# A change to a kernel

A Trainium2 kernel in raw Bass. Each change is traced through the code before it is run; then its result is given, and at the end why.

## The inputs

From the reference program:

~~~python
D_MODEL = 1024
BATCH = 1
SEQ = 256
DEPTH = 2
HEAD_DIM = 64
A_HEADS = 4
A_WIDTH = A_HEADS * HEAD_DIM
B_WIDTH = 256
SHORT_CONV = 3
C_WIDTH = 256
CONF_CONV = 31
D_Q_HEADS = 8
D_KV_HEADS = 2
D_GROUP = D_Q_HEADS // D_KV_HEADS
D_WIDTH = D_Q_HEADS * HEAD_DIM
D_KV_WIDTH = D_KV_HEADS * HEAD_DIM
WINDOW = 128
Q_BLOCK = 128
N_BRANCH = 4
REL_BUCKETS = 32
REL_MAX_DIST = 128
PLE_DIM = 256
D_FF = 2816
EPS = 1e-6
NEG_INF = -1e30
A_QKV_END = 3 * A_WIDTH
A_F_END = A_QKV_END + A_HEADS
B_END = A_F_END + 3 * B_WIDTH
C_END = B_END + 2 * C_WIDTH
D_END = C_END + D_WIDTH + 2 * D_KV_WIDTH
N_IN = D_END + N_BRANCH * D_MODEL
kernel_name = 'hybrid_gated_parallel_mixer'
_drawn_inputs = setup_inputs
def setup_inputs(seed: int = 0) -> dict:
    key = jax.random.key(seed)
    ks = iter(jax.random.split(key, 48))
    def nrm(shape, scale):
        return scale * jax.random.normal(next(ks), shape, jnp.float32)
    def gain(shape):
        return 1.0 + nrm(shape, 0.05)
    D, F = D_MODEL, D_FF
    return {
        'x': nrm((BATCH, SEQ, D), 1.0),
        'p': nrm((DEPTH, BATCH, SEQ, PLE_DIM), 1.0),
        'ffn1_norm_pre': gain((DEPTH, D)),
        'ffn1_w_gu': nrm((DEPTH, D, 2 * F), D ** -0.5),
        'ffn1_w_down': nrm((DEPTH, F, D), F ** -0.5),
        'ffn1_norm_post': gain((DEPTH, D)),
        'mix_norm_pre': gain((DEPTH, D)),
        'w_in': nrm((DEPTH, D, N_IN), D ** -0.5),
        'b_forget': 3.0 + nrm((DEPTH, A_HEADS), 1.0),
        'b_gate': nrm((DEPTH, N_BRANCH * D), 0.1),
        'conv_short': nrm((DEPTH, SHORT_CONV, B_WIDTH), SHORT_CONV ** -0.5),
        'conv_dw': nrm((DEPTH, CONF_CONV, C_WIDTH), CONF_CONV ** -0.5),
        'conv_dw_bias': nrm((DEPTH, C_WIDTH), 0.02),
        'conv_ln_gain': gain((DEPTH, C_WIDTH)),
        'conv_ln_bias': nrm((DEPTH, C_WIDTH), 0.02),
        'attn_sinks': nrm((DEPTH, D_Q_HEADS), 0.5),
        'rel_bias': nrm((REL_BUCKETS, D_Q_HEADS), 0.5),
        'w_br_a': nrm((DEPTH, A_WIDTH, D), A_WIDTH ** -0.5),
        'w_br_b': nrm((DEPTH, B_WIDTH, D), B_WIDTH ** -0.5),
        'w_br_c': nrm((DEPTH, C_WIDTH, D), C_WIDTH ** -0.5),
        'w_br_d': nrm((DEPTH, D_WIDTH, D), D_WIDTH ** -0.5),
        'w_o': nrm((DEPTH, D, D), D ** -0.5),
        'mix_norm_post': gain((DEPTH, D)),
        'ffn2_norm_pre': gain((DEPTH, D)),
        'ffn2_w_gu': nrm((DEPTH, D, 2 * F), D ** -0.5),
        'ffn2_w_down': nrm((DEPTH, F, D), F ** -0.5),
        'ffn2_norm_post': gain((DEPTH, D)),
        'ple_norm_gate': gain((DEPTH, D)),
        'w_ple_gate': nrm((DEPTH, D, D), D ** -0.5),
        'w_ple': nrm((DEPTH, PLE_DIM, D), PLE_DIM ** -0.5),
        'ple_norm_post': gain((DEPTH, D)),
    }
def setup_inputs(seed=0):
    import zlib
    import numpy as np
    out = dict(_drawn_inputs(seed))
    spreads = {}
    factors = {'conv_dw_bias': 2.863, 'conv_ln_bias': 6.015, 'attn_sinks': 8.0, 'ple_norm_gate': 6.13}
    for name, (base, spread) in spreads.items():
        noise = np.random.default_rng([zlib.crc32(name.encode()), seed]).standard_normal(out[name].shape)
        drawn = base * np.exp(spread * noise) if base else spread * noise
        out[name] = __import__('jax').numpy.asarray(drawn.astype(out[name].dtype))
    for name, factor in factors.items():
        out[name] = (out[name] * factor).astype(out[name].dtype)
    return out
~~~

## The kernel

This version passes the check below. Parts that the changes do not touch are left out, as marked.

~~~python
import math
from contextlib import ExitStack
import numpy as np
import concourse.bass as bass
from concourse import mybir
F32 = mybir.dt.float32
F32R = mybir.dt.float32r
ALU = mybir.AluOpType
ACT = mybir.ActivationFunctionType
AX = mybir.AxisListType
D = 1024
SEQ = 256
DEPTH = 2
DFF = 2816
TOK = SEQ // 128
KT = D // 128
HD = 64
AH, DH, DG = 4, 8, 4
CW = 256
KC, KS = 31, 3
EPS = 1e-6
NEG = -1e30
BUCKETS, MAXDIST, WINDOW = 32, 128, 128
# ... lines 24 to 28 left out
HEAD_COLS = 2820
HEAD_CHUNKS = 6
# ... lines 31 to 33 left out
FFN_UNITS = 3 * NCH
U_FFN1 = 0
U_HEAD = U_FFN1 + FFN_UNITS
U_GATE1 = U_HEAD + 2 * HEAD_CHUNKS
U_BR_B = U_GATE1 + 8
# ... lines 39 to 41 left out
U_BR_C = U_BR_D + 2
U_WO = U_BR_C + 1
U_FFN2 = U_WO + 4
U_PLE = U_FFN2 + FFN_UNITS
U_PGATE = U_PLE + 1
UNITS = U_PGATE + 4
# ... lines 48 to 51 left out
def bucket(dist):
    exact = BUCKETS // 2
    if dist < exact:
        return dist
    return min(exact + int(math.log(dist / exact) / math.log(MAXDIST / exact) * (BUCKETS - exact)), BUCKETS - 1)
# ... lines 57 to 60 left out
    for first, g in ((U_GATE1, 0), (U_GATE2, 4)):
# ... lines 62 to 64 left out
def event_families():
    turns = [f"{e}_{t}{half}" for e in range(5) for t in range(TOK) for half in range(2)]
# ... lines 67 to 72 stand in the diff
        "br": [x for x in quarters if x[-1] != "3"], "gb": quarters,
        "add": [f"{i}_{q}" for i in (1, 2) for q in range(4)],
        "merged_": [str(q) for q in range(4)],
# ... lines 76 to 91 stand in the diff
    def sem(self, name):
        name = self.places[name][0] if name in self.places else name
        if name not in self.sems:
# ... lines 95 to 105 stand in the diff
        ev = Events(nc, stack)
        sem = ev.sem
        def sb(name, shape, dt=F32):
            return stack.enter_context(nc.sbuf_tensor(name, shape, dt))
# ... lines 110 to 113 left out
        hg = sb("hg", [128, TOK, D])
        xhi = sb("xhi", [128, KT, SEQ], F32R)
        xlo = sb("xlo", [128, KT, SEQ], F32R)
        yhi = sb("yhi", [128, 8, SEQ], F32R)
        ylo = sb("ylo", [128, 8, SEQ], F32R)
        proj = sb("proj", [128, TOK, HEAD_COLS])
        gates = sb("gates", [128, TOK, 2 * D])
        gbias = sb("gbias", [128, 2, 512])
        gpre = sb("gpre", [128, D])
        gpost = sb("gpost", [128, D])
        qz = sb("qz", [128, DH, SEQ])
        kz = sb("kz", [128, 2, SEQ])
        S = sb("S", [128, 2, 1024])
# ... lines 127 to 129 left out
        bandD = sb("bandD", [128, DH, SEQ])
# ... lines 131 to 134 left out
        lnp = sb("lnp", [128, 2, CW])
# ... lines 136 to 142 stand in the diff
        upad = proj[:, :, C_BG:C_BG + SEQ + KS - 1]
        gpad = proj[:, :, C_QD:C_QD + SEQ + KC - 1]
# ... lines 145 to 155 stand in the diff
        def rs(s, t): return st[:, 32 + 2 * s + t:33 + 2 * s + t]
        def ve(s, t): return st[:, 144 + t:145 + t]
        N_PRE = {0: 3, 1: 4, 3: 5, 4: 6}
# ... lines 159 to 191 left out
        def two(bank, k=2):
            return ps[:, bank, :].rearrange("p (k n) -> p k n", k=k)
        def wide(bank):
            return ps[:, bank:bank + 2, :].rearrange("p a b -> p (a b)")
# ... lines 196 to 198 left out
        FB = {0: 4, 1: 4, 2: 4}
        FB[1] = 0
# ... lines 201 to 208 left out
        def _(sp):
            def bc(dst, src, name):
                return sp.dma_start(dst, src.to_broadcast([128, dst.shape[-1]])).then_inc(sem(name), 16)
# ... lines 212 to 215 left out
            with sp.Fori(0, DEPTH) as L:
# ... lines 217 to 240 left out
                def down(u, w, r0, base=None):
                    v = slot(u, 2)
                    load(u, v[:, 0, :], w[L, bass.ds(r0, 128), :], v[:, 1, :], w[L, bass.ds(r0 + 128, 128), :], base)
                def ffn(b, f, extra):
                    wg, wd = A[f"ffn{f}_w_gu"], A[f"ffn{f}_w_down"]
                    gate_up(b, wg, 0, 0)
                    extra(0)
                    gate_up(b + 1, wg, 1, 0)
                    gate_up(b + 2, wg, 0, 256)
                    gate_up(b + 3, wg, 1, 256)
                    extra(1)
                    down(b + 4, wd, 0)
                    with sp.Fori(2, NCH) as j:
                        Uj = sp.snap(U0 + j * 3)
                        c0 = sp.snap(j * 256)
                        r0 = sp.snap(j * 256 - 256)
                        gate_up(b - 1, wg, 0, c0, Uj)
                        gate_up(b, wg, 1, c0, Uj)
                        down(b + 1, wd, r0, Uj)
                    down(b + FFN_UNITS - 1, wd, DFF - 256)
                def small(dst, src):
                    sp.dma_start(dst, src).then_inc(sem("small"), 16)
                def extra1(i):
                    if i == 0:
# ... lines 265 to 270 stand in the diff
                    small(lnp[:, 0, :], A["conv_ln_gain"][bass.ds(L, 1), :].to_broadcast([128, CW]))
# ... lines 272 to 278 stand in the diff
                    n = min(512, HEAD_COLS - 512 * c)
# ... lines 280 to 287 stand in the diff
                for g in range(8):
# ... lines 289 to 298 left out
                for i in range(4):
# ... lines 300 to 315 stand in the diff
                sp.dma_start(out[0, t * 128:(t + 1) * 128, :], h[:, t, :]).then_inc(sem("out"), 16)
# ... lines 317 to 328 stand in the diff
                R0 = act.snap(L * (UNITS // RING * UNIT_INCS))
                H0 = act.snap(L * NCH)
                def after(name):
                    ev.wait(act, name, L, L1)
                def used(u):
                    act.wait_ge(sem("unit_used"), U0 + (u + 1 + RING))
                def hi(u, n=512):
                    act.wait_ge(sem(f"raw{u % RING}"), R0 + UNIT_INCS * (u // RING + 1))
                    act.wait_ge(sem("unit_used"), U0 + (u + 1))
                    s, d = (v[:, u % RING, :].rearrange("p (k n) -> p k n", k=4)[:, :, 0:n] for v in (raw, whi))
                    act.activation(d, s, ACT.Copy).then_inc(sem("hi_ready"), 1)
# ... lines 340 to 343 left out
                def mean_square(dst, src, width, junk, name):
                    act.activation(junk, src, ACT.Square, scale=width ** -0.5, accum_out=dst)\
                       .then_inc(sem(name), 1)
                def copy(dst, src, wait, name, scale=1.0):
                    after(wait)
                    act.activation(dst, src, ACT.Copy, scale=scale).then_inc(sem(name), 1)
                def transposed(e, t):
# ... lines 351 to 367 stand in the diff
# ... lines 368 to 370 left out
                        act.activation(silu[:, tok, :], ps[:, tok, 0:256], ACT.Silu,
                                       scale=rs(N_PRE[e], tok)).then_inc(sem(f"silu{f}_{tok}"), 1)
# ... lines 373 to 379 stand in the diff
# ... lines 380 to 399 left out
                    for t in range(TOK):
# ... lines 401 to 407 stand in the diff
# ... lines 408 to 428 left out
                def sigmoid_gates(first_chunk, i):
                    act.wait_ge(sem("gate_pre"), act.snap(L * 16) + (2 * first_chunk + 4))
                    act.activation(gates[:, :, (i % 2) * D:(i % 2 + 1) * D], gates[:, :, (i % 2) * D:(i % 2 + 1) * D],
                                   ACT.Sigmoid).then_inc(sem(f"sig{i}"), 1)
                hi(0)
# ... lines 434 to 444 stand in the diff
                        n = min(512, HEAD_COLS - 512 * c)
# ... lines 446 to 456 left out
                        act.activation(zt[:, 1], zt[:, 0], ACT.Abs).then_inc(sem("zabs"), 1)
                        after("zabs")
                        act.activation(zt[:, 1], zt[:, 1], ACT.Exp, scale=-1.0).then_inc(sem("zexp"), 1)
                        after("zexp")
                        act.activation(zt[:, 1], zt[:, 1], ACT.Ln, bias=1.0).then_inc(sem("zln"), 1)
# ... lines 462 to 530 left out
                    if u == 64:
                        copy(yhi[:, Y[2]:Y[2] + 2, :], two(7), "t6", "ych")
# ... lines 533 to 543 stand in the diff
                    after("pd") if t == 0 else used(U_PLE)
                    mean_square(ms(N_PLE, t), wide(PB[t]), D, gates[:, t, 0:D], f"ms{N_PLE}_{t}")
                for t in range(TOK):
                    after(f"rs{N_PRE[4]}_{t}")
                    after("gd") if t == 0 else used(UNITS - 1)
                    act.activation(gates[:, t, D:2 * D], wide(GB[t]), ACT.Sigmoid,
                                   scale=rs(N_PRE[4], t)).then_inc(sem(f"pg_{t}"), 1)
        @block.vector
        def _(dve):
            dve.memset(st[:, 0:40], 0.0).then_inc(sem("lo_ready"), RING)
            dve.memset(st[:, 40:80], 0.0).then_inc(sem("unit_used"), RING)
# ... lines 555 to 579 stand in the diff
                U0 = dve.snap(L * UNITS)
                H0 = dve.snap(L * NCH)
                def after(name):
                    ev.wait(dve, name, L, L1)
                def used(u):
                    dve.wait_ge(sem("unit_used"), U0 + (u + 1 + RING))
                def lo(u, n=512, Uj=None):
                    dve.wait_ge(sem("hi_ready"), (U0 if Uj is None else Uj) + (u + 1))
                    d, a, b = (v[:, u % RING, :].rearrange("p (k n) -> p k n", k=4)[:, :, 0:n]
                               for v in (wlo, raw, whi))
                    dve.tensor_tensor(d, a, b, ALU.subtract).then_inc(sem("lo_ready"), 1)
# ... lines 591 to 593 left out
                def transposed(e, t):
                    for half in range(2):
                        k, q = slice(4 * half, 4 * half + 4), slice(t * 128, (t + 1) * 128)
                        minus(xlo[:, k, q], two(TB[e][t][half], 4), xhi[:, k, q],
                              f"xhi{e}_{t}{half}", f"xlo{e}_{t}{half}")
# ... lines 599 to 623 stand in the diff
                        dve.scalar_tensor_tensor(out=hact[:, tok, :], in0=ps[:, tok, 256:512],
                                                 scalar=rs(N_PRE[e], tok), in1=silu[:, tok, :],
                                                 op0=ALU.mult, op1=ALU.mult).then_inc(sem(f"hact{f}_{tok}"), 1)
                    def hidden(j, buf):
# ... lines 628 to 634 stand in the diff
# ... lines 635 to 652 left out
                    for t in range(TOK):
# ... lines 654 to 660 stand in the diff
# ... lines 661 to 676 left out
                    dve.tensor_tensor(sexp[:, c["buf"], 0:n], sk, sums(p)[:, 0:n], ALU.subtract)
# ... lines 678 to 684 left out
                        dve.tensor_tensor(sums(p)[:, 0:n], sums(p)[:, 0:n], sexp[:, c["buf"], 0:n], ALU.add)\
# ... lines 686 to 708 left out
                def branch(i, u, gate_slot, bank):
                    after(f"sig{i}")
                    for q in range(4):
# ... lines 712 to 717 left out
                        if i == 3:
                            after(f"add2_{q}")
                            after(f"gb{i}_{q}")
                            dve.tensor_tensor(m, m, g, ALU.add).then_inc(sem(f"merged_{q}"), 1)
# ... lines 722 to 724 left out
# ... lines 725 to 737 stand in the diff
# ... lines 738 to 745 left out
                    if u == 37:
                        for t in range(TOK):
                            after(f"proj1_{t}")
                        dve.tensor_tensor(zt[:, 0], proj[:, :, C_F:C_F + AH],
                                          bfs[:, :].unsqueeze(1).to_broadcast([128, TOK, AH]), ALU.add)\
# ... lines 751 to 756 stand in the diff
# ... lines 757 to 778 left out
                    if u == 48:
# ... lines 780 to 788 left out
# ... lines 789 to 794 stand in the diff
# ... lines 795 to 819 left out
                        dve.tensor_reduce(st[:, 146:148], two(6), AX.X, ALU.add).then_inc(sem("lnsum"), 1)
                        after("lnsum")
                        dve.tensor_scalar(st[:, 148:150], st[:, 146:148], -1.0 / CW, None, ALU.mult)\
                           .then_inc(sem("lnmean"), 1)
# ... lines 824 to 834 left out
                    if u == 65:
# ... lines 836 to 846 stand in the diff
                    after(f"rs{N_PLE}_{t}")
                    dve.scalar_tensor_tensor(out=gates[:, t, 0:D], in0=wide(PB[t]), scalar=rs(N_PLE, t),
                                             in1=gpost[:, :], op0=ALU.mult, op1=ALU.mult).then_inc(sem(f"pn_{t}"), 1)
                for t in range(TOK):
# ... lines 851 to 855 left out
                    dve.tensor_tensor(h[:, t, :], h[:, t, :], gates[:, t, 0:D], ALU.add).then_inc(sem(f"h3_{t}"), 1)
        @block.gpsimd
# ... lines 858 to 869 stand in the diff
# ... lines 870 to 873 left out
            select(cstc[:, 0:1], ALU.is_ge, 0.0, -AH, [[0, 1]], 1).then_inc(sem("c_c"), 1)
            select(cstc[:, 1:2], ALU.is_ge, 0.0, AH - 1, [[0, 1]], -1).then_inc(sem("c_c"), 1)
            select(cstc[:, 2:6], ALU.not_equal, 1.0, 0, [[-1, AH]], 1).then_inc(sem("c_c"), 1)
            pool.wait_ge(sem("c_c"), 5)
# ... lines 878 to 895 stand in the diff
                    n, w = len(PIECE[p]["heads"]), 128 * PIECE[p]["nk"]
                    tt(v, v, sums(p)[:, 0:n].unsqueeze(2).to_broadcast([128, n, w]), ALU.mult, f"pn_{p}")
                def add_branch(i, gate_slot):
                    for q in range(4):
# ... lines 900 to 902 left out
# ... lines 903 to 910 stand in the diff
# ... lines 911 to 923 left out
# ... lines 924 to 933 stand in the diff
            with pe.Fori(0, DEPTH) as L:
                L1 = pe.snap(L + 1)
# ... lines 936 to 938 left out
                def after(name):
                    ev.wait(pe, name, L, L1)
                def split(u, Uj=None):
                    pe.wait_ge(sem("lo_ready"), (U0 if Uj is None else Uj) + (u + 1 + RING))
# ... lines 943 to 952 left out
                def unit_cols(u, half, t, bank, n=512):
                    q = slice(t * 128, (t + 1) * 128)
                    for k in range(4):
                        kt = 4 * half + k
                        w = slice(512 * k, 512 * k + n)
# ... lines 958 to 967 stand in the diff
                                ins = mm3([ps[:, bank + n, :]], xh[:, kt0 + k, q], xl[:, kt0 + k, q],
                                          [whi[:, sl, w[n]]], [wlo[:, sl, w[n]]], False, True)
                                if 2 * t + n < 3:
                                    ins.then_inc(sem(f"br{quarter}_{2 * t + n}"), 1)
                            return ins
                        ins = mm3([ps[:, bank + n, :] for n in range(2)], xh[:, kt0 + k, q], xl[:, kt0 + k, q],
                                  [whi[:, sl, x] for x in w], [wlo[:, sl, x] for x in w],
                                  first and k == 0, last and k == 1)
                    return ins
                def done(ins):
                    ins.then_inc(sem("unit_used"), 1)
# ... lines 979 to 981 left out
                def turn(e, t, src, waits, bank_waits):
                    for half in range(2):
                        after(waits[half])
                        if bank_waits:
                            after(bank_waits[half])
                        for k in range(4):
                            c = 512 * half + 128 * k
# ... lines 989 to 995 stand in the diff
# ... lines 996 to 1006 left out
                    def hidden(j):
                        for t in range(TOK):
                            pe.wait_ge(sem(f"hact{f}_{t}"), j)
                        for k in range(2):
# ... lines 1011 to 1018 stand in the diff
                            split(b + half)
                            ins = unit_cols(b + half, half, t, t)
                            if t == 1:
# ... lines 1022 to 1027 stand in the diff
                    pe.wait_ge(sem(f"htlo{f}"), H0 + 1)
# ... lines 1029 to 1044 left out
                    hidden(H0 + NCH - 1)
# ... lines 1046 to 1059 stand in the diff
                    v = ps_view(p)
                    q = slice(128 * c["qb"], 128 * c["qb"] + 128)
                    keys = slice(0, 128 * c["nk"])
# ... lines 1063 to 1094 left out
                        ins.then_inc(sem(name), 1)
# ... lines 1096 to 1115 stand in the diff
                                ins.then_inc(sem(f"head{c}"), 1)
                        done(ins)
                    elif u < U_BR_B or U_GATE2 <= u < U_BR_D:
                        g, half = ((u - U_GATE1) // 2, (u - U_GATE1) % 2) if u < U_BR_B else \
# ... lines 1120 to 1243 left out
                    if u == 63:
                        after("lnm")
# ... lines 1246 to 1263 stand in the diff
                ffn(U_FFN2, 2, 3, p_turn)
                split(U_PLE)
# ... lines 1266 to 1272 stand in the diff
                    else:
                        done(ins)
                    turn_hg(4, t)
                for i in range(4):
                    u = U_PGATE + i
# ... lines 1278 to 1284 stand in the diff
                            ins.then_inc(sem("gd"), 1)
# ... lines 1286 to 1304 left out
~~~

## The check

Each version is built for the chip and then run in the instruction-level simulator with its race detector on. The run must end, and the outputs must be finite and agree with the reference within bounds. A version can fail by a data race, a semaphore race, a deadlock, NaN or inf, wrong values, a read of memory that it has not written, or a refusal by the build. The simulator fills memory that was never written with NaN and refuses most reads of bytes that still belong to an earlier tile. The race detector takes semaphore waits and drains, with what follows from them, as order. Queue order serves between TensorE's matmuls and transposes, except in the row-tile case below; on another engine it does not order a compute instruction's write after an earlier compute instruction's read, whatever the distance. It also counts as data races, when nothing orders them, two engines on one PSUM bank and 32-partition quadrant, reads included; two matmuls from different row tiles of one tiling mode into one bank and quadrant; and two Pool instructions in which different Q7 cores both read or both write the same 16 partitions, the cores being counted from each operand's start partition. A wait on an engine's compute instruction covers its earlier compute instructions. Most reads of SBUF or PSUM bytes last written under another tensor's name are refused, padding included.

## Change 1, to the kernel above

~~~diff
--- before.py
+++ after.py
@@ -67,6 +67,7 @@
     norms = [f"{n}_{t}" for n in NORMS for t in range(TOK)]
     quarters = [f"{i}_{q}" for i in range(4) for q in range(4)]
     rounds = [f"{p}_{r}" for p in PIECES for r in range(ROUNDS[p])]
+    ends = [f"{s}_{t}" for s in range(3) for t in range(TOK)]
     fam = {
         "xt": turns, "xhi": turns, "xlo": turns,
         "ms": norms, "ve": norms, "rs": norms,
@@ -76,16 +77,27 @@
         "proj": [f"{c}_{t}" for c in range(HEAD_CHUNKS) for t in range(TOK)],
         "head": [str(c) for c in range(HEAD_CHUNKS)],
         "gate": [str(g) for g in range(8)],
-        "h": [f"{i}_{t}" for i in range(3) for t in range(TOK)],
-        "n": [f"{i}_{t}" for i in range(3) for t in range(TOK)],
-        "hg": [f"{e}_{t}" for e in (0, 1, 3, 4) for t in range(TOK)],
+        "h": ends, "n": ends, "tm": ends, "tg": ends, "hp": ends,
+        "hg": [f"{e}_{t}{half}" for e in (0, 1, 3, 4) for t in range(TOK) for half in range(2)],
         "tp_": rounds, "te_": rounds,
     }
     for kind in ("sc_", "sm_", "ma_", "nm_", "ex_", "rc_", "pn_", "pv_", "yh_", "yl_"):
         fam[kind] = PIECES
     for kind in ("mb_", "sx_", "sa_"):
         fam[kind] = PIECES[2:]
-    return {kind + x: (kind, n + 1, len(xs)) for kind, xs in fam.items() for n, x in enumerate(xs)}
+    fam["gg"] = ["0", "1", "2"]
+    places = {kind + x: (kind, n + 1, len(xs)) for kind, xs in fam.items() for n, x in enumerate(xs)}
+    for chain, names in {
+        "forget_terms": ["zabs", "zexp", "zln"],
+        "layer_norm": ["lnsum", "lnmean", "xc0", "xc1", "lng0", "lng1"],
+        "branch_products": ["cgxb", "glu", "lny", "lnm"],
+        "queries": ["qA", "qD0", "qD1"],
+        "keys": ["kA", "kD"],
+        "gains_halved": ["gh0", "gh2"],
+        "cb_copies": ["uT", "bgT"],
+    }.items():
+        places.update({x: (chain, n + 1, len(names)) for n, x in enumerate(names)})
+    return places
 class Events:
     def __init__(self, nc, stack):
         self.nc, self.stack, self.sems, self.places = nc, stack, {}, event_families()
@@ -95,11 +107,12 @@
             self.sems[name] = self.stack.enter_context(self.nc.semaphore(name))
         return self.sems[name]
     def wait(self, eng, name, L, L1):
-        if name in self.places:
-            _, place, n = self.places[name]
-            eng.wait_ge(self.sem(name), eng.snap(L * n) + place)
-        else:
-            eng.wait_ge(self.sem(name), L1)
+        eng.wait_ge(self.sem(name), self.count(eng, name, L, L1))
+    def count(self, eng, name, L, L1):
+        if name not in self.places:
+            return L1
+        _, place, n = self.places[name]
+        return eng.snap(L * n) + place
 def build(nc, A, out):
     stack = ExitStack()
     with stack:
@@ -136,7 +149,7 @@
         bfs = sb("bfs", [128, AH])
         snk = sb("snk", [128, DH])
         st = sb("st", [128, 160])
-        epsc = sb("epsc", [128, 8])
+        epsc = sb("epsc", [128, 12])
         relT = sb("relT", [DH, BUCKETS])
         acc = proj[:, :, C_QA:C_QA + SEQ]
         bgT = proj[:, :, C_KA:C_KA + SEQ]
@@ -145,11 +158,13 @@
         decL = hg[:, 1, :].rearrange("p (h q) -> p h q", h=AH)
         decR = PT[:, 2:4, :].rearrange("p a b -> p (a b)")
         cwrow = PT[0:35, 0:2, :].rearrange("p a b -> p (a b)")
-        pin = gates[:, :, D:D + CW]
+        pin = proj[:, :, 0:CW]
+        tmp = gates[:, :, 0:D]
+        hpre = gates[:, :, D:2 * D]
         silu = S[:, 0, 0:512].rearrange("p (t n) -> p t n", t=TOK)
         hact = S[:, 1, 0:512].rearrange("p (t n) -> p t n", t=TOK)
         kdup = hg[:, 0, 0:512].rearrange("p (t g r d) -> p t g r d", t=TOK, g=2, r=2)
-        relrow = S[0:DH, 0, 0:512]
+        relrow = bandD[0:DH, 0:2, :].rearrange("p a b -> p (a b)")
         relscr = nc.dram_tensor("rel_scratch", (DH, 128, 512), F32, kind="Internal").ap()
         ps = stack.enter_context(nc.psum_tensor("ps", [128, 8, 512], F32))
         def ms(s, t): return st[:, 2 * s + t:2 * s + t + 1]
@@ -265,6 +280,9 @@
                         bc(gpre[:, :], A["ffn1_norm_pre"][bass.ds(L, 1), :], "gpre0")
                         return
                     bc(gpost[:, :], A["ffn1_norm_post"][bass.ds(L, 1), :], "gpost0")
+                    sp.wait_ge(sem("relscr"), 16)
+                    sp.dma_start(bandD[:, :, :], bass.AP(relscr.tensor, 127, [[511, 128], [128 * 512, DH], [1, SEQ]]))\
+                      .then_inc(sem("band"), 16)
                     small(cwrow[0:KC, :], A["conv_dw"][L, :, :])
                     small(cwrow[KC:KC + KS, :], A["conv_short"][L, :, :])
                     small(cwrow[34:35, :], A["conv_dw_bias"][bass.ds(L, 1), :])
@@ -272,7 +290,7 @@
                     small(lnp[:, 1, :], A["conv_ln_bias"][bass.ds(L, 1), :].to_broadcast([128, CW]))
                     small(bfs[:, :], A["b_forget"][bass.ds(L, 1), :].to_broadcast([128, AH]))
                     small(snk[:, :], A["attn_sinks"][bass.ds(L, 1), :].to_broadcast([128, DH]))
-                    ev.wait(sp, "hg0_1", L, L1)
+                    ev.wait(sp, "hg0_11", L, L1)
                     bc(gpre[:, :], A["mix_norm_pre"][bass.ds(L, 1), :], "gpre1")
                 ffn(U_FFN1, 1, extra1)
                 for c in range(HEAD_CHUNKS):
@@ -280,8 +298,9 @@
                     cols(U_HEAD + 2 * c, A["w_in"], 0, 512 * c, n)
                     cols(U_HEAD + 2 * c + 1, A["w_in"], 512, 512 * c, n)
                     if c == 2:
-                        ev.wait(sp, "hg1_1", L, L1)
+                        ev.wait(sp, "h0_1", L, L1)
                         bc(gpost[:, :], A["mix_norm_post"][bass.ds(L, 1), :], "gpost1")
+                        ev.wait(sp, "hg1_11", L, L1)
                         bc(gpre[:, :], A["ffn2_norm_pre"][bass.ds(L, 1), :], "gpre3")
                         gate_bias(sp, L, 0)
                         gate_bias(sp, L, 1)
@@ -300,16 +319,17 @@
                     rows(U_WO + i, A["w_o"], 256 * i)
                 def extra2(i):
                     if i == 1:
-                        ev.wait(sp, "hg3_1", L, L1)
+                        ev.wait(sp, "h1_1", L, L1)
+                        bc(gpost[:, :], A["ffn2_norm_post"][bass.ds(L, 1), :], "gpost2")
+                        ev.wait(sp, "hg3_11", L, L1)
+                        bc(gpre[:, :], A["ple_norm_gate"][bass.ds(L, 1), :], "gpre4")
                         sp.dma_start(pin, A["p"][L, 0, :, :].rearrange("(t p) n -> p t n", p=128))\
                           .then_inc(sem("p_in"), 16)
-                        bc(gpost[:, :], A["ffn2_norm_post"][bass.ds(L, 1), :], "gpost2")
-                        bc(gpre[:, :], A["ple_norm_gate"][bass.ds(L, 1), :], "gpre4")
                 ffn(U_FFN2, 2, extra2)
                 rows(U_PLE, A["w_ple"], 0)
                 for i in range(4):
                     rows(U_PGATE + i, A["w_ple_gate"], 256 * i)
-                ev.wait(sp, "hg4_1", L, L1)
+                ev.wait(sp, "h2_1", L, L1)
                 bc(gpost[:, :], A["ple_norm_post"][bass.ds(L, 1), :], "gpost3")
             for t in range(TOK):
                 sp.wait_ge(sem(f"h3_{t}"), DEPTH + 1)
@@ -317,12 +337,6 @@
             sp.wait_ge(sem("out"), 16 * TOK)
         @block.scalar
         def _(act):
-            act.wait_ge(sem("relrow"), 1)
-            act.dma_start(relscr[:, :, :], relrow.unsqueeze(1).to_broadcast([DH, 128, 512])).then_inc(sem("relscr"), 16)
-            act.wait_ge(sem("relscr"), 16)
-            for hh in range(DH):
-                act.dma_start(bandD[:, hh, :], bass.AP(relscr.tensor, hh * 128 * 512 + 127, [[511, 128], [1, SEQ]]))\
-                   .then_inc(sem("band"), 16)
             with act.Fori(0, DEPTH) as L:
                 L1 = act.snap(L + 1)
                 U0 = act.snap(L * UNITS)
@@ -351,17 +365,24 @@
                     for half in range(2):
                         copy(xhi[:, 4 * half:4 * half + 4, t * 128:(t + 1) * 128], two(TB[e][t][half], 4),
                              f"xt{e}_{t}{half}", f"xhi{e}_{t}{half}")
-                def pre_stats(e, hname):
+                def pre_stats(e, t, hname):
+                    after(f"{hname}_{t}")
+                    mean_square(ms(N_PRE[e], t), h[:, t, :], D, gates[:, t, 0:D], f"ms{N_PRE[e]}_{t}")
+                def boundary(s, e, nxt):
+                    after(f"f{s}_0")
+                    mean_square(ms(s, 0), wide(FB[s]), D, hg[:, 0, :], f"ms{s}_0")
+                    hi(nxt + 1)
+                    transposed(e, 0)
+                    used(nxt - 1)
+                    mean_square(ms(s, 1), wide(FB[s] + 2), D, hg[:, 1, :], f"ms{s}_1")
                     for t in range(TOK):
-                        after(f"{hname}_{t}")
-                        mean_square(ms(N_PRE[e], t), h[:, t, :], D, gates[:, t, 0:D], f"ms{N_PRE[e]}_{t}")
-                def boundary(s, e, last):
-                    for t in range(TOK):
-                        after(f"f{s}_0") if t == 0 else used(last)
-                        mean_square(ms(s, t), wide(FB[s] + 2 * t), D, hg[:, t, :], f"ms{s}_{t}")
-                    for t in range(TOK):
-                        transposed(e, t)
-                    pre_stats(e, f"h{s}")
+                        after(f"n{s}_{t}")
+                        act.activation(tmp[:, t, :], wide(FB[s] + 2 * t), ACT.Copy, scale=rs(s, t))\
+                           .then_inc(sem(f"tm{s}_{t}"), 1)
+                    transposed(e, 1)
+                    pre_stats(e, 0, f"h{s}")
+                    hi(nxt + 2)
+                    pre_stats(e, 1, f"h{s}")
                 def ffn(b, f, e):
                     def gate(tok, j, u=None, Uj=None):
                         if tok == 0:
@@ -373,7 +394,6 @@
                     def hidden(j, buf):
                         act.wait_ge(sem(f"ht{f}"), j)
                         act.activation(yhi[:, 2 * buf:2 * buf + 2, :], two(2), ACT.Copy).then_inc(sem(f"hthi{f}"), 1)
-                    hi(b + 2)
                     hi(b + 3)
                     for t in range(TOK):
                         after(f"rs{N_PRE[e]}_{t}")
@@ -401,7 +421,6 @@
                         gate(t, H0 + NCH, b + 30)
                     hi(b + 33)
                     hidden(H0 + NCH, 1)
-                    hi(b + 34)
                 def exps(p):
                     c = PIECE[p]
                     v = s_view(p)
@@ -434,11 +453,13 @@
                 hi(1)
                 for t in range(TOK):
                     transposed(0, t)
-                pre_stats(0, "h3")
+                for t in range(TOK):
+                    pre_stats(0, t, "h3")
+                hi(2)
                 ffn(U_FFN1, 1, 0)
-                boundary(0, 1, U_HEAD - 1)
+                boundary(0, 1, U_HEAD)
                 for u in range(U_HEAD, U_WO + 4):
-                    if u + 2 < U_WO + 6:
+                    if U_HEAD < u < U_WO + 3:
                         hi(u + 2, HEAD_COLS - 5 * 512 if u + 2 in (U_GATE1 - 2, U_GATE1 - 1) else 512)
                     if U_HEAD <= u < U_GATE1 and (u - U_HEAD) % 2:
                         c = (u - U_HEAD) // 2
@@ -533,11 +554,11 @@
                     if u == 65:
                         for t in range(TOK):
                             transposed(2, t)
-                boundary(1, 3, U_FFN2 - 1)
+                boundary(1, 3, U_FFN2)
                 ffn(U_FFN2, 2, 3)
                 copy(yhi[:, 4:6, :], two(3), "tp", "ph")
-                boundary(2, 4, U_PLE - 1)
-                for u in range(U_PGATE + 1, UNITS):
+                boundary(2, 4, U_PLE)
+                for u in range(U_PGATE + 2, UNITS):
                     hi(u)
                 for t in range(TOK):
                     after(f"ms{N_PRE[4]}_{t}")
@@ -555,25 +576,9 @@
             dve.memset(st[:, 80:160], 0.0)
             dve.memset(lf[:, :, :, :], 0.0).then_inc(sem("lf0"), 1)
             dve.memset(qz[:, :, :], 0.0).then_inc(sem("qz0"), 1)
-            dve.memset(relrow, NEG).then_inc(sem("rel0"), 1)
-            dve.wait_ge(sem("rel0"), 1)
-            dve.wait_ge(sem("rel_in"), 16)
-            lo_d = 0
-            while lo_d < WINDOW:
-                hi_d = lo_d
-                while hi_d < WINDOW and bucket(hi_d) == bucket(lo_d):
-                    hi_d += 1
-                b = bucket(lo_d)
-                ins = dve.tensor_copy(relrow[:, 256 - hi_d:256 - lo_d],
-                                      relT[:, b:b + 1].to_broadcast([DH, hi_d - lo_d]))
-                lo_d = hi_d
-            ins.then_inc(sem("relrow"), 1)
             dve.wait_ge(sem("x_in"), 16 * TOK)
             for t in range(TOK):
                 dve.memset(zt[:, t], 0.0).then_inc(sem(f"h3_{t}"), 1)
-            dve.wait_ge(sem("relscr"), 16)
-            dve.wait_ge(sem("band"), 16 * DH)
-            dve.wait_ge(sem("masks"), 1)
             with dve.Fori(0, DEPTH) as L:
                 L1 = dve.snap(L + 1)
                 L16 = dve.snap(L * 16 + 16)
@@ -599,25 +604,24 @@
                 def premult(e, t, hname):
                     dve.wait_ge(sem(f"gpre{e}"), L16)
                     after(f"{hname}_{t}")
-                    dve.tensor_tensor(hg[:, t, :], h[:, t, :], gpre[:, :], ALU.mult).then_inc(sem(f"hg{e}_{t}"), 1)
-                def post1(s, t):
-                    dve.wait_ge(sem(f"gpost{s}"), L16)
-                    after(f"rs{s}_{t}")
-                    dve.scalar_tensor_tensor(out=hg[:, t, :], in0=wide(FB[s] + 2 * t), scalar=rs(s, t),
-                                             in1=gpost[:, :], op0=ALU.mult, op1=ALU.mult).then_inc(sem(f"n{s}_{t}"), 1)
-                def post2(s, t):
-                    after(f"n{s}_{t}")
-                    dve.scalar_tensor_tensor(out=h[:, t, :], in0=hg[:, t, :], scalar=1.0 if s == 1 else 0.5,
-                                             in1=h[:, t, :], op0=ALU.mult, op1=ALU.add).then_inc(sem(f"h{s}_{t}"), 1)
-                def boundary(s, e):
-                    post1(s, 0)
-                    post2(s, 0)
-                    premult(e, 0, f"h{s}")
-                    post1(s, 1)
-                    transposed(e, 0)
-                    post2(s, 1)
-                    premult(e, 1, f"h{s}")
-                    transposed(e, 1)
+                    for half in range(2):
+                        c = slice(512 * half, 512 * half + 512)
+                        dve.tensor_tensor(hg[:, t, c], h[:, t, c], gpre[:, c], ALU.mult)\
+                           .then_inc(sem(f"hg{e}_{t}{half}"), 1)
+                def boundary(s, e, nxt):
+                    for t in range(TOK):
+                        after(f"gg{s}")
+                        after(f"rs{s}_{t}")
+                        dve.scalar_tensor_tensor(out=hg[:, t, :], in0=wide(FB[s] + 2 * t), scalar=rs(s, t),
+                                                 in1=gpre[:, :], op0=ALU.mult, op1=ALU.mult)\
+                           .then_inc(sem(f"n{s}_{t}"), 1)
+                        after(f"n{s}_{t}")
+                        for half in range(2):
+                            c = slice(512 * half, 512 * half + 512)
+                            dve.tensor_tensor(hg[:, t, c], hg[:, t, c], hpre[:, t, c], ALU.add)\
+                               .then_inc(sem(f"hg{e}_{t}{half}"), 1)
+                        transposed(e, t)
+                        lo(nxt + 1 + t)
                 def ffn(b, f, e):
                     def act_up(tok, j):
                         dve.wait_ge(sem(f"silu{f}_{tok}"), j)
@@ -628,7 +632,6 @@
                         dve.wait_ge(sem(f"hthi{f}"), j)
                         dve.tensor_tensor(ylo[:, 2 * buf:2 * buf + 2, :], two(2), yhi[:, 2 * buf:2 * buf + 2, :],
                                           ALU.subtract).then_inc(sem(f"htlo{f}"), 1)
-                    lo(b + 2)
                     lo(b + 3)
                     for t in range(TOK):
                         act_up(t, H0 + 1)
@@ -654,7 +657,6 @@
                         act_up(t, H0 + NCH)
                     lo(b + 33)
                     hidden(H0 + NCH, 1)
-                    lo(b + 34)
                 def softmax_in(p):
                     c = PIECE[p]
                     n, nk, v = len(c["heads"]), c["nk"], s_view(p)
@@ -725,13 +727,15 @@
                 transposed(0, 0)
                 lo(1)
                 transposed(0, 1)
+                lo(2)
                 ffn(U_FFN1, 1, 0)
-                boundary(0, 1)
+                boundary(0, 1, U_HEAD)
                 C0 = dve.snap(L * KC)
                 B0 = dve.snap(L * KS)
                 dve.wait_ge(sem("small"), dve.snap(L * (16 * 7)) + 16 * 7)
                 for u in range(U_HEAD, U_WO + 4):
-                    lo(u + 2, HEAD_COLS - 5 * 512 if u + 2 in (U_GATE1 - 2, U_GATE1 - 1) else 512)
+                    if U_HEAD < u < U_WO + 3:
+                        lo(u + 2, HEAD_COLS - 5 * 512 if u + 2 in (U_GATE1 - 2, U_GATE1 - 1) else 512)
                     g = gate_chunk(u)
                     if g is not None:
                         dve.wait_ge(sem(f"gbias{g % 2}"), dve.snap(L * 128) + 32 * (g // 2 + 1))
@@ -751,6 +755,7 @@
                            .then_inc(sem("z"), 1)
                     if u == 38:
                         after("zln")
+                        dve.wait_ge(sem("masks"), 1)
                         dve.tensor_scalar(zt[:, 0], zt[:, 0], 0.0, None, ALU.min).then_inc(sem("zmin"), 1)
                         after("zmin")
                         dve.tensor_tensor(lf[:, :, 0, 0:AH], zt[:, 1], zt[:, 0], ALU.subtract)
@@ -789,6 +794,7 @@
                         dve.tensor_tensor(acc[:, :, :], acc[:, :, :], bgT[:, :, :], ALU.mult).then_inc(sem("yb"), 1)
                     if u == 50:
                         minus(ylo[:, Y[1]:Y[1] + 2, :], acc[:, :, :], yhi[:, Y[1]:Y[1] + 2, :], "ybh", "ybl")
+                        dve.wait_ge(sem("band"), L16)
                         softmax_in("D0")
                     if u == 51:
                         softmax_out("D0")
@@ -836,11 +842,11 @@
                         branch(3, U_BR_C, 1, 4)
                         for t in range(TOK):
                             transposed(2, t)
-                boundary(1, 3)
+                boundary(1, 3, U_FFN2)
                 ffn(U_FFN2, 2, 3)
                 minus(ylo[:, 4:6, :], two(3), yhi[:, 4:6, :], "ph", "pl")
-                boundary(2, 4)
-                for u in range(U_PGATE + 1, UNITS):
+                boundary(2, 4, U_PLE)
+                for u in range(U_PGATE + 2, UNITS):
                     lo(u)
                 dve.wait_ge(sem("gpost3"), L16)
                 for t in range(TOK):
@@ -858,12 +864,13 @@
         def _(pool):
             pool.memset(epsc[:, 0:4], EPS).then_inc(sem("c_eps"), 1)
             pool.memset(epsc[:, 4:8], -0.5).then_inc(sem("c_half"), 1)
+            pool.memset(epsc[:, 8:12], 0.5).then_inc(sem("c_half"), 1)
             pool.memset(ident[:, :], 0.0).then_inc(sem("c_id"), 1)
             pool.memset(cumU[:, :], 1.0).then_inc(sem("c_u"), 1)
             pool.memset(maskA[:, :], 0.0).then_inc(sem("c_m"), 1)
             pool.memset(cstc[:, 0:2], 1.0).then_inc(sem("c_c"), 1)
             pool.memset(cstc[:, 2:8], 0.0).then_inc(sem("c_c"), 1)
-            for name, n in (("c_eps", 1), ("c_half", 1), ("c_id", 1), ("c_u", 1), ("c_m", 1), ("c_c", 2)):
+            for name, n in (("c_eps", 1), ("c_half", 2), ("c_id", 1), ("c_u", 1), ("c_m", 1), ("c_c", 2)):
                 pool.wait_ge(sem(name), n)
             def select(ap, op, fill, base, pattern, cm):
                 return pool.affine_select(out=ap, in_=ap, compare_op=op, fill=fill, base=base, pattern=pattern,
@@ -878,18 +885,60 @@
             select(cstc[:, 0:1], ALU.is_ge, 0.0, 2 * AH - 1, [[0, 1]], -1).then_inc(sem("c_c"), 1)
             pool.wait_ge(sem("c_c"), 6)
             select(cstc[:, 2:6], ALU.not_equal, 1.0, -AH, [[-1, AH]], 1).then_inc(sem("masks"), 1)
+            pool.memset(relrow, NEG).then_inc(sem("rel0"), 1)
+            pool.wait_ge(sem("rel0"), 1)
+            pool.wait_ge(sem("rel_in"), 16)
+            lo_d = 0
+            while lo_d < WINDOW:
+                hi_d = lo_d
+                while hi_d < WINDOW and bucket(hi_d) == bucket(lo_d):
+                    hi_d += 1
+                b = bucket(lo_d)
+                ins = pool.tensor_copy(relrow[:, 256 - hi_d:256 - lo_d],
+                                      relT[:, b:b + 1].to_broadcast([DH, hi_d - lo_d]))
+                lo_d = hi_d
+            ins.then_inc(sem("relrow"), 1)
+            pool.wait_ge(sem("relrow"), 1)
+            pool.dma_start(relscr[:, :, :], relrow.unsqueeze(1).to_broadcast([DH, 128, 512])).then_inc(sem("relscr"), 16)
             with pool.Fori(0, DEPTH) as L:
                 L1 = pool.snap(L + 1)
+                L16 = pool.snap(L * 16 + 16)
                 def after(name):
                     ev.wait(pool, name, L, L1)
-                def root(s):
-                    for t in range(TOK):
+                def root(s, ts=range(TOK)):
+                    for t in ts:
                         after(f"ms{s}_{t}")
                         pool.tensor_tensor(ve(s, t), ms(s, t), epsc[:, 0:1], ALU.add).then_inc(sem(f"ve{s}_{t}"), 1)
                         after(f"ve{s}_{t}")
                         pool.tensor_tensor(rs(s, t), ve(s, t), epsc[:, 4:5], ALU.pow).then_inc(sem(f"rs{s}_{t}"), 1)
                 def tt(dst, a, b, op, name):
                     pool.tensor_tensor(dst, a, b, op).then_inc(sem(name), 1)
+                def gains(s, e):
+                    if s == 1:
+                        after("merged_3")
+                    pool.wait_ge(sem(f"gpre{e}"), L16)
+                    for t in range(TOK):
+                        tt(hpre[:, t, :], h[:, t, :], gpre[:, :], ALU.mult, f"hp{s}_{t}")
+                    pool.wait_ge(sem(f"gpost{s}"), L16)
+                    if s != 1:
+                        tt(gpost[:, :], gpost[:, :], epsc[:, 8:9].to_broadcast([128, D]), ALU.mult, f"gh{s}")
+                        after(f"gh{s}")
+                    after(f"hp{s}_1")
+                    tt(gpre[:, :], gpre[:, :], gpost[:, :], ALU.mult, f"gg{s}")
+                def residual(s, e):
+                    def scale(t):
+                        after(f"tm{s}_{t}")
+                        tt(tmp[:, t, :], tmp[:, t, :], gpost[:, :], ALU.mult, f"tg{s}_{t}")
+                    def add(t):
+                        after(f"tg{s}_{t}")
+                        tt(h[:, t, :], h[:, t, :], tmp[:, t, :], ALU.add, f"h{s}_{t}")
+                    root(s)
+                    scale(0)
+                    add(0)
+                    scale(1)
+                    root(N_PRE[e], [0])
+                    add(1)
+                    root(N_PRE[e], [1])
                 def normalise(p):
                     after(f"rc_{p}")
                     v = s_view(p)
@@ -903,8 +952,8 @@
                         tt(m, m, gates[:, t, gate_slot * D + n * 512:gate_slot * D + n * 512 + 512], ALU.add,
                            f"add{i}_{q}")
                 root(N_PRE[0])
-                root(0)
-                root(N_PRE[1])
+                gains(0, 1)
+                residual(0, 1)
                 normalise("A0")
                 normalise("A1")
                 for t in range(TOK):
@@ -924,10 +973,10 @@
                 after("lnsig")
                 tt(lnx2, lnx2, lnj2, ALU.mult, "lnm")
                 add_branch(2, 0)
-                root(1)
-                root(N_PRE[3])
-                root(2)
-                root(N_PRE[4])
+                gains(1, 3)
+                residual(1, 3)
+                gains(2, 4)
+                residual(2, 4)
                 root(N_PLE)
         @block.tensor
         def _(pe):
@@ -958,10 +1007,10 @@
                         ins = mm3([ps[:, bank, 0:n]], xhi[:, kt, q], xlo[:, kt, q],
                                   [whi[:, u % RING, w]], [wlo[:, u % RING, w]], kt == 0, kt == KT - 1)
                     return ins
-                def unit_rows(u, xh, xl, kt0, t, bank, first, last, quarter=None):
+                def unit_rows(u, xh, xl, kt0, t, bank, first, last, quarter=None, ks=range(2)):
                     q = slice(t * 128, (t + 1) * 128)
                     sl = u % RING
-                    for k in range(2):
+                    for k in ks:
                         w = [slice(D * k + 512 * n, D * k + 512 * n + 512) for n in range(2)]
                         if quarter is not None and last and k == 1:
                             for n in range(2):
@@ -989,7 +1038,7 @@
                             ins = transpose(two(TB[e][t][half], 4)[:, k, :], src[:, t, c:c + 128])
                         ins.then_inc(sem(f"xt{e}_{t}{half}"), 1)
                 def turn_hg(e, t):
-                    turn(e, t, hg, [f"hg{e}_{t}"] * 2, [f"xlo{e}_0{half}" for half in range(2)] if t else None)
+                    turn(e, t, hg, [f"hg{e}_{t}{half}" for half in range(2)], [f"xlo{e}_0{half}" for half in range(2)] if t else None)
                 def ffn(b, f, e, extra=None):
                     def chunk(j, u, Uj=None):
                         split(u, Uj)
@@ -1011,8 +1060,10 @@
                             for t in range(TOK):
                                 ins = transpose(two(2)[:, k, t * 128:(t + 1) * 128], hact[:, t, 128 * k:128 * k + 128])
                         ins.then_inc(sem(f"ht{f}"), 1)
-                    def down(u, t, buf, first, last):
-                        return unit_rows(u, yhi, ylo, 2 * buf, t, 4 + 2 * t, first, last)
+                    def down(u, t, buf, first, last, ks=range(2)):
+                        return unit_rows(u, yhi, ylo, 2 * buf, t, 4 + 2 * t, first, last, ks=ks)
+                    if e == 3:
+                        after("tm1_0")
                     for t in range(TOK):
                         for half in range(2):
                             after(f"xlo{e}_{t}{half}")
@@ -1022,6 +1073,8 @@
                                 done(ins)
                             elif half == 1:
                                 ins.then_inc(sem(f"gu{f}"), 1)
+                            else:
+                                turn_hg(e, 1)
                     chunk(H0 + 1, b + 2)
                     hidden(H0 + 1)
                     chunk_b(b + 3)
@@ -1046,14 +1099,15 @@
                     chunk_b(b + 30)
                     pe.wait_ge(sem(f"htlo{f}"), H0 + NCH - 1)
                     split(b + 31)
-                    down(b + 31, 0, 0, False, False)
+                    down(b + 31, 0, 0, False, False, [0])
                     hidden(H0 + NCH)
+                    down(b + 31, 0, 0, False, False, [1])
                     if extra:
                         extra()
-                    done(down(b + 31, 1, 0, False, False))
                     pe.wait_ge(sem(f"htlo{f}"), H0 + NCH)
                     split(b + 32)
                     down(b + 32, 0, 1, False, True).then_inc(sem(f"f{0 if f == 1 else 2}_0"), 1)
+                    done(down(b + 31, 1, 0, False, False))
                     done(down(b + 32, 1, 1, False, True))
                 def scores(p):
                     c = PIECE[p]
@@ -1096,20 +1150,27 @@
                 def pcol(c0):
                     return lambda t: proj[:, t, c0:c0 + 128]
                 pe.wait_ge(sem("ident"), 1)
+                turn_hg(0, 0)
+                ffn(U_FFN1, 1, 0)
+                turn_hg(1, 0)
                 for t in range(TOK):
-                    turn_hg(0, t)
-                ffn(U_FFN1, 1, 0)
-                for t in range(TOK):
-                    turn_hg(1, t)
-                for u in range(U_HEAD, U_WO):
+                    for half in range(2):
+                        after(f"xlo1_{t}{half}")
+                        split(U_HEAD + half)
+                        ins = unit_cols(U_HEAD + half, half, t, t)
+                        if t == 1:
+                            done(ins)
+                        elif half == 1:
+                            ins.then_inc(sem("head0"), 1)
+                        else:
+                            turn_hg(1, 1)
+                for u in range(U_HEAD + 2, U_WO):
                     if u < U_GATE1:
                         c, half = (u - U_HEAD) // 2, (u - U_HEAD) % 2
                         n = min(512, HEAD_COLS - 512 * c)
                         split(u)
                         for t in range(TOK):
-                            if c == 0:
-                                after(f"xlo1_{t}{half}")
-                            elif half == 0 and c >= 2:
+                            if half == 0 and c >= 2:
                                 after(f"proj{c - 2}_{t}")
                             ins = unit_cols(u, half, t, 2 * (c % 2) + t, n)
                             if t == 0 and half == 1:
@@ -1246,18 +1307,17 @@
                         turn_cols(7, [pcol(C_CA), pcol(C_CA + 128)], "t6")
                 for t in range(TOK):
                     turn(2, t, hg, [f"merged_{2 * t}", f"merged_{2 * t + 1}"], None)
-                for i in range(4):
+                for i, t in ((0, 0), (0, 1), (1, 0), (1, 1), (2, 0), (3, 0), (2, 1), (3, 1)):
                     u = U_WO + i
                     split(u)
-                    for t in range(TOK):
-                        if i == 0:
-                            after(f"xlo2_{t}1")
-                        ins = unit_rows(u, xhi, xlo, 2 * i, t, FB[1] + 2 * t, i == 0, i == 3)
-                        if i == 3 and t == 0:
-                            ins.then_inc(sem("f1_0"), 1)
-                    done(ins)
-                for t in range(TOK):
-                    turn_hg(3, t)
+                    if i == 0:
+                        after(f"xlo2_{t}1")
+                    ins = unit_rows(u, xhi, xlo, 2 * i, t, FB[1] + 2 * t, i == 0, i == 3)
+                    if t == 1:
+                        done(ins)
+                    elif i == 3:
+                        ins.then_inc(sem("f1_0"), 1)
+                turn_hg(3, 0)
                 def p_turn():
                     pe.wait_ge(sem("p_in"), pe.snap(L * 16) + 16)
                     turn_cols(3, [lambda t: pin[:, t, 0:128], lambda t: pin[:, t, 128:256]], "tp")
@@ -1266,7 +1326,7 @@
                 after("pl")
                 for t in range(TOK):
                     if t == 1:
-                        after("n2_0")
+                        after("tm2_0")
                     ins = unit_rows(U_PLE, yhi, ylo, 4, t, PB[t], True, True)
                     if t == 0:
                         ins.then_inc(sem("pd"), 1)
@@ -1278,7 +1338,7 @@
                     split(u)
                     for t in range(TOK):
                         if i == 0:
-                            after(f"n2_1")
+                            after("tm2_1")
                             after(f"xlo4_{t}1")
                         ins = unit_rows(u, xhi, xlo, 2 * i, t, GB[t], i == 0, i == 3)
                         if i == 3 and t == 0:
~~~

### Trace

1. Inventory, in diff order.
- `event_families`/`Events`: split `hg` names per half, new `tm`, `tg`, `hp`, `gg` families, seven chains sharing one semaphore each, new `count`.
- `epsc` grows to 12 columns. `pin` moves to `proj[:, :, 0:CW]`; `tmp`/`hpre` are the two halves of `gates`; `relrow` moves into `bandD`.
- SP: one `bandD` DMA per layer; gain loads wait on `h{s}_1` or `hg{e}_11`.
- ACT: relrow DMA removed; new `boundary(s, e, nxt)` with `tm` copies and moved `hi` calls.
- DVE: relrow build removed; boundary computes `hg` from `gpre`*`gpost` and `hpre`; `lo` moved; `masks`/`band` waits moved.
- Pool: builds relrow, adds `gains` and `residual`.
- PE: turn of t=1 moves inside the first units; down and WO orders change; waits become `tm`.

2. Event counts. `hg` has 16 names: places 1..4 are hg0_00, 01, 10, 11, and hg1_00 is 5. DVE issues `premult(0,0)`, `premult(0,1)`, then boundary t=0 halves 0, 1 and t=1 halves 0, 1: the same order. `tm`, `n`, `tg`, `h`, `hp` hold 6 each. Pool adds h in order t=0, 1; tg_0 precedes tg_1 through `scale`. In layer 1, h0_1 waits 6+2=8. These agree.

3. Chains. `zabs`, `zexp`, `zln` are visible on ACT, each behind the previous, counts 1, 2, 3 (4, 5, 6 in layer 1). `gh0`, `gh2` are both Pool. `lnsum`, `lnmean` are ordered by `after("lnsum")`. The incrementing lines for `queries`, `keys`, `cb_copies`, and most of `branch_products` and `layer_norm` are left out. In a chain, whose names are waited for at their own counts, names incremented by two unordered engines would be a semaphore race at a wait for a partial count; no printed line shows one.

4. Ring lookahead. With 33 units per FFN, U_HEAD=33, U_WO=66, U_FFN2=70, U_PLE=103, U_PGATE=104, UNITS=108. Layer start does `hi(0)`, `hi(1)`, `hi(2)`; ffn starts at `hi(b+3)` and ends with `hi(b+33)`=33. Boundary does 34, 35. The loop's `U_HEAD < u < U_WO + 3` gives u=34→36 through u=68→70. Boundary 1 does 71, 72, and ffn2 runs 73..103. Boundary 2 does 104, 105; the last loop does 106, 107. DVE's `lo` follows the same list. No unit is skipped or doubled.

5. Does `hi(nxt+1)` hang inside boundary? It waits for unit nxt-2. PE signals `f{..}_0` on down(b+32, 0), then runs `done(down(b+31, 1...))`, which depends on nothing later. At WO the new list finishes units 0, 1, 2, 3 in order on t=1, and `f1_0` follows (3,0). This closes.

6. Boundary cycle check for s=2. PE: U_PLE t=0, turn_hg(4,0), then `after("tm2_0")`. ACT: ms2_0, hi(104), transposed(4,0), `used(102)`, ms2_1, then n2_0 → tm2_0, n2_1 → tm2_1, transposed(4,1). Pool root(2) serves rs2_0 before waiting ms2_1, so DVE reaches n2_0, hg4_00/01 and transposed(4,0) first. n2_1 needs rs2_1 and `lo(104)`, neither of which needs PE's t=1. No cycle. `hi(nxt+2)` sits behind `h{s}_0`, which needs tm, already issued. For s=1, `after("tm1_0")` precedes PE's t=1 turn, while tm1_0 needs only n1_0 and the earlier transposed(3,0).

7. PSUM. ACT's ms read precedes DVE's n through rs, and tm follows n: the two readers never overlap. FFN2's units write banks 0 and 1, which `wide(0)` of tm1_0 reads; that wait is present. Bank 2 is written by `hidden` after xlo3_1x; xlo follows xhi, which follows tm1_1 on ACT. Banks 4–7 after s=0 have the same cover through xlo1_11. U_PLE's second output and the gate banks now wait on tm2_0 and tm2_1. TB, PB and GB values are left out. The t=1 turn now follows units in bank 0; the old code already wrote bank 0 with only xlo{e}_00 and xlo{e}_01 waited while the t=1 transposes could be unread, so those transposes cannot lie in bank 0 in a version that is race-free.

8. Does layer 1's early bank 0 write meet layer 0's last reads? xlo0_00 on DVE comes after both pn_t and both h3_t, which follow pg_t. Closed.

9. Gains. gpre1 is loaded after hg0_11. Pool waits it, writes hpre, waits `hp0_1`, then rewrites gpre; DVE reads gpre after gg0. gpre3 loads after hg1_11, so n0_1 has finished. At layer end the wait is now `h2_1`: it follows tg2_1, tm2_1, n2_1, so DVE's last gpre read is covered before gpre0. Within a layer gpost is reloaded only after h{s}_1, which follows tg{s}_1. Algebra: hg = y·rs·gpost·gpre·0.5 + h·gpre, without 0.5 for s=1, equals the old product.

10. `hpre` hazards. s=1 waits `merged_3`, DVE's last gate use. s=2 waits gpre4, loaded after hg3_11. ACT's pg_t overwrites it after transposed(4, t), hence after hg4_t1. `tmp`: the pre_stats junk overwrites tmp only after h{s}_t. h's writer waits hp_1, and ms was waited in root. Closed.

11. `pin` in proj columns 0:256: the DMA waits hg3_11, which lies behind rs1_1, ms1_1 and `used(U_WO+3)`, so all four engines' proj reads are past. PE reads after p_in; the next layer's writes follow `tp`.

12. relrow: Pool memset, wait rel0, wait rel_in, copies, wait relrow, DMA with relscr. All operands start at partition 0. SP waits relscr before overwriting bandD. Largest index is 127+511·127+7·65536+255=524031, under 524288. Layer 1's reload follows layer 0's h2_1. DVE waits band L16 before D0, and masks at u=38, ahead of lf; earlier mask users are not printed.

13. New Pool operands are SBUF only. `c_half` reaches 2 before use. Broadcast of `epsc[:, 8:9]` reads written bytes. Growth is 16 bytes.

14. No printed access is left unordered. The riskiest new access is the delayed ACT read of the FB banks by tm, closed by the tm waits and the xhi→xlo chain. The residual risk is the unseen chain increments and TB banks. The forecast is that the version passes.

Verdict before the run: it passes the check (chance of passing: 80 in 100).

### Result

The version passed the check.

## Why change 1 passed

A near version failed with a data race:

~~~text
PsumBankConflict: PSUM bank conflict (core 0): Activation READ(ps) and the earlier DVE READ(ps) both use PSUM bank 4, partitions 0-31, and nothing orders them: the earlier instruction is DVE instruction #83 and engine Activation is only synchronized with DVE instructions through #82.
[cut]
~~~

From that version to this one:

~~~diff
--- before.py
+++ after.py
@@ -370,13 +370,15 @@
                     mean_square(ms(N_PRE[e], t), h[:, t, :], D, gates[:, t, 0:D], f"ms{N_PRE[e]}_{t}")
                 def boundary(s, e, nxt):
+                    after(f"f{s}_0")
+                    mean_square(ms(s, 0), wide(FB[s]), D, hg[:, 0, :], f"ms{s}_0")
+                    hi(nxt + 1)
+                    transposed(e, 0)
+                    used(nxt - 1)
+                    mean_square(ms(s, 1), wide(FB[s] + 2), D, hg[:, 1, :], f"ms{s}_1")
                     for t in range(TOK):
-                        after(f"f{s}_0") if t == 0 else used(nxt - 1)
-                        mean_square(ms(s, t), wide(FB[s] + 2 * t), D, hg[:, t, :], f"ms{s}_{t}")
-                        after(f"rs{s}_{t}")
+                        after(f"n{s}_{t}")
                         act.activation(tmp[:, t, :], wide(FB[s] + 2 * t), ACT.Copy, scale=rs(s, t))\
                            .then_inc(sem(f"tm{s}_{t}"), 1)
-                        if t == 0:
-                            hi(nxt + 1)
-                        transposed(e, t)
+                    transposed(e, 1)
                     pre_stats(e, 0, f"h{s}")
                     hi(nxt + 2)
@@ -931,7 +933,6 @@
                         after(f"tg{s}_{t}")
                         tt(h[:, t, :], h[:, t, :], tmp[:, t, :], ALU.add, f"h{s}_{t}")
-                    root(s, [0])
+                    root(s)
                     scale(0)
-                    root(s, [1])
                     add(0)
                     scale(1)
~~~

The easiest place to break was the overlap of two PSUM readers at the block boundary. DVE reads `wide(FB[s] + 2 * t)` to form `n{s}_{t}`, and ACT reads the same banks for `tmp`. What keeps them apart is `after(f"n{s}_{t}")` in front of ACT's Copy. ACT's earlier squares are ordered on the other side: `ms{s}_{t}` feeds Pool's `root`, and DVE waits `rs{s}_{t}` before it reads.

The near version had `after(f"rs{s}_{t}")` there instead. DVE waits for that same event, so `rs` released both readers and ordered neither. Its message names an Activation read and an earlier DVE read of bank 4, with ACT synchronized only through #82 while the read is #83. With `FB = {0: 4, 1: 4, 2: 4}` and `FB[1] = 0`, the pair is likely the `n0_0` and `tm0_0` reads; the message does not name them.

The new order also issues `transposed(e, 0)` and the second `mean_square` before the copies, so not even the wait on `n{s}_0` holds back the `ms{s}_1` that `rs{s}_1` needs, and the wait on `n{s}_1` comes after the `xhi` copies that DVE's `transposed(e, 0)` needs.

The rule that reads collide comes from the stated check and the message. The Trainium skill's PSUM page agrees, giving a ScalarE read with a VectorE read on one bank and quadrant as a hardware error. Neither version's chip behaviour was run.

The trace in hindsight. One clause of step 6 is too narrow: `tm1_0` does not need "only n1_0 and the earlier transposed(3,0)", because on ACT it also stands behind `used(nxt - 1)` and the second `mean_square`. PE finishes that unit before `turn_hg(3, 0)`, so still no cycle closes. Step 7 decided it: of "ACT's ms read precedes DVE's n through rs, and tm follows n", the second half is exactly the order that the near version lacked. Step 6 settled that the added wait closes no cycle: Pool's `root` serves `rs2_0` before it waits for `ms2_1`. Step 12's largest index recounts to 524031, below 524288.

Step 5's "unit nxt-2" rests on `RING`, whose value is not printed. Step 3's chain increments and step 7's TB, PB and GB banks also rest on left-out lines. The pass settles those doubts for this checker: no semaphore race, deadlock or bank conflict was reported.

To carry over. When a change gives a second engine its own read of a PSUM bank, check that one reader waits for the other reader's completion; a wait that both share on a common input releases them together. Then check that the new wait does not hold back what the first reader needs.
